# A change to a kernel

A Trainium2 kernel in Tile. Each change is traced through the code before it is run; then its result is given, and at the end why.

## The inputs

From the reference program:

~~~python
D_MODEL = 1024
BATCH = 1
SEQ = 512
DEPTH = 2
CHUNK = 64
N_MIXERS = 2
N_LAYERS_A = (DEPTH + 1) // 2
N_LAYERS_B = DEPTH // 2
A_HEADS = 8
A_HEAD_DIM = 64
A_V_DIM = 2 * A_HEAD_DIM
Q_BLOCK = 128
T5_BUCKETS = 32
T5_MAX_DIST = 1024
B_HEADS = 16
B_HEAD_DIM = D_MODEL // B_HEADS
LEFT_CHUNKS = 8
BAND = (LEFT_CHUNKS + 1) * CHUNK
MAX_REL = 256
N_EXPERTS = 16
N_GROUPS = 4
E_PER_GROUP = N_EXPERTS // N_GROUPS
TOPK_GROUPS = 1
TOP_K = 2
D_FF_EXPERT = 512
NORM_EPS = 1e-6
NEG_INF = -1e30
kernel_name = "hybrid_diffattn_chunkattn_grouped_moe"
_drawn_inputs = setup_inputs
def setup_inputs(seed: int = 0) -> dict:
    key = jax.random.key(seed)
    ks = jax.random.split(key, 24)
    D, F, E = D_MODEL, D_FF_EXPERT, N_EXPERTS
    nrm = lambda k, shape, s: jax.random.normal(k, shape, jnp.float32) * s
    gain = lambda k, shape: 1.0 + 0.02 * jax.random.normal(k, shape, jnp.float32)
    return {
        "x": nrm(ks[0], (BATCH, SEQ, D), 1.0),
        "c": nrm(ks[1], (BATCH, D), 1.0),
        "ada_w": nrm(ks[2], (DEPTH, D, 6 * D), 0.5 * D ** -0.5),
        "ada_b": nrm(ks[3], (DEPTH, 6 * D), 0.01),
        "norm_mix_g": gain(ks[4], (DEPTH, D)),
        "norm_ffn_g": gain(ks[5], (DEPTH, D)),
        "t5_bias": nrm(ks[6], (T5_BUCKETS, A_HEADS), 0.2),
        "a_w_qkv": nrm(ks[7], (N_LAYERS_A, D, 3 * D), D ** -0.5),
        "a_q_gain": gain(ks[8], (N_LAYERS_A, A_HEAD_DIM)),
        "a_k_gain": gain(ks[9], (N_LAYERS_A, A_HEAD_DIM)),
        "a_lambda": nrm(ks[10], (N_LAYERS_A, 4, A_HEAD_DIM), 0.1),
        "a_subln_g": gain(ks[11], (N_LAYERS_A, A_V_DIM)),
        "a_w_o": nrm(ks[12], (N_LAYERS_A, D, D), D ** -0.5),
        "b_w_qkv": nrm(ks[13], (N_LAYERS_B, D, 3 * D), D ** -0.5),
        "b_q_gain": gain(ks[14], (N_LAYERS_B, B_HEAD_DIM)),
        "b_k_gain": gain(ks[15], (N_LAYERS_B, B_HEAD_DIM)),
        "b_rel_bias": nrm(ks[16], (N_LAYERS_B, B_HEADS, 2 * MAX_REL + 1), 0.2),
        "b_w_o": nrm(ks[17], (N_LAYERS_B, D, D), D ** -0.5),
        "router_w": nrm(ks[18], (D, E), D ** -0.5),
        "router_bias": nrm(ks[19], (E,), 0.01),
        "moe_w_gate": nrm(ks[20], (DEPTH, E, D, F), D ** -0.5),
        "moe_w_up": nrm(ks[21], (DEPTH, E, D, F), D ** -0.5),
        "moe_w_down": nrm(ks[22], (DEPTH, E, F, D), F ** -0.5),
    }
def setup_inputs(seed=0):
    import zlib
    import numpy as np
    out = dict(_drawn_inputs(seed))
    spreads = {}
    factors = {'norm_mix_g': 4.612,
     'a_q_gain': 7.605,
     'a_k_gain': 5.93,
     'a_subln_g': 3.519,
     'b_q_gain': 8.0,
     'b_k_gain': 8.0,
     'b_rel_bias': 4.97}
    for name, (base, spread) in spreads.items():
        noise = np.random.default_rng([zlib.crc32(name.encode()), seed]).standard_normal(out[name].shape)
        drawn = base * np.exp(spread * noise) if base else spread * noise
        out[name] = __import__('jax').numpy.asarray(drawn.astype(out[name].dtype))
    for name, factor in factors.items():
        out[name] = (out[name] * factor).astype(out[name].dtype)
    return out
~~~

## The kernel

This version passes the check below. Parts that the changes do not touch are left out, as marked.

~~~python
import math
from contextlib import ExitStack
from itertools import islice
import numpy as np
import concourse.bass as bass
import concourse.tile as tile
from concourse import mybir
from concourse._compat import with_exitstack
F32 = mybir.dt.float32
F32R = mybir.dt.float32r
BF = mybir.dt.bfloat16
F16 = mybir.dt.float16
# ... lines 13 to 18 left out
D = 1024
S = 512
NT = S // 128
# ... lines 22 to 31 left out
class Ring:
    def __init__(self, nc, pool, tag, bufs):
        self.nc, self.pool, self.tag, self.bufs = nc, pool, tag, bufs
        self.todo, self.ready, self.live = [], [], []
# ... lines 36 to 38 left out
    def pump(self):
        while len(self.live) < self.bufs and self.todo:
# ... lines 41 to 45 left out
            self.todo.pop(0)
# ... lines 47 to 52 left out
    def take(self):
        return self.ready.pop(0)
    def done(self, t):
# ... lines 56 to 58 left out
        while self.live and self.live[0][1]:
            self.live.pop(0)
        self.pump()
def run_streams(streams):
    live = [[g, float(tot), 0.0] for g, tot in streams]
    while live:
# ... lines 65 to 78 left out
):
    nc = tc.nc
    V, A, P, G = nc.vector, nc.scalar, nc.tensor, nc.gpsimd
# ... lines 82 to 85 left out
    ringp = ctx.enter_context(tc.tile_pool(name="ring", bufs=1))
# ... lines 87 to 97 left out
    def bg_step(n=1, q=None):
        for _ in range(n):
            v = q if q is not None else fin_bg or bg
            if v:
                v.pop(0)()
# ... lines 103 to 117 left out
    def rsqrt_g(n, src, scale, eps):
# ... lines 119 to 123 left out
        for _ in range(3):
# ... lines 125 to 153 left out
    A.activation(cth, ccol, AF.Exp, scale=-1.0)
    V.tensor_scalar(cth, cth, 1.0, None, op0=OP.add)
# ... lines 156 to 158 left out
    ring = Ring(nc, ringp, "ring", R_A)
# ... lines 160 to 187 left out
    def mixer_items(l):
        items = []
        for n in range(len(BLOCKS)):
            new = [ada_item(*al.pop(0)) for _ in range(ada_after[l][n])]
# ... lines 192 to 195 left out
    ring.add([ada_item0(0, i) for i in range(4)] + [w_item(0, BLOCKS[0])] + [ada_item0(1, i) for i in range(4)]
             + mixer_items(0))
# ... lines 198 to 201 left out
    def square(t, nb, sq):
        A.activation(sq, xs[:, t, 512 * nb:512 * nb + 512], AF.Square, accum_out=ssq[:, t, nb:nb + 1])
# ... lines 204 to 209 left out
    V.tensor_scalar(ident, jp, 0.0, None, op0=OP.is_equal)
    before = const.tile([128, 128], F16)
    V.tensor_scalar(before, jp, 0.0, None, op0=OP.is_gt)
# ... lines 213 to 216 left out
    slot1 = const.tile([128, 128], BF)
# ... lines 218 to 223 left out
    aux = const.tile([128, NT, NE, 5], BF)
# ... lines 225 to 254 left out
    def gains(rws, lamb, lpr):
# ... lines 256 to 261 left out
        A.activation(lam2[:, 2:4], lam2[:, 0:2], AF.Exp)
# ... lines 263 to 267 left out
    wsp = ctx.enter_context(tc.tile_pool(name="wsp", bufs=4))
    def split_half(raw, k, scale=None, eng=V, later=None):
        s = slice(1024 * k, 1024 * k + 1024)
        hi = wsp.tile([128, 1024], F32R, tag="whi", name="whi")
        lo = wsp.tile([128, 1024], F32R, tag="wlo", name="wlo")
# ... lines 273 to 275 left out
        A.activation(hi, raw[:, s], AF.Copy)
        if later is None:
            eng.tensor_sub(lo, raw[:, s], hi.bitcast(F32))
        else:
            later.append(lambda: eng.tensor_sub(lo, raw[:, s], hi.bitcast(F32)))
        return hi, lo
# ... lines 282 to 330 left out
    def cols_first(h):
        cols(0, mod_ps[2], [(n, h, 2 * h + n) for n in (1, 0)])
        if h:
            mod_ps.pop(0)
# ... lines 335 to 343 left out
    def ada_next(l, g, j, acc):
        if ada_tot:
            ada_tot.pop()()
# ... lines 347 to 355 left out
        for k in range(2):
# ... lines 357 to 359 left out
            elif k:
                A.activation(acc[k], w, AF.Copy, scale=cj)
# ... lines 362 to 368 left out
    def ada_end(l, g):
        mr = mod_ps[1]
        V.tensor_add(mr, mod_ps.pop(0), mr)
        at = (((1, 2), (0, 0)), ((2, 2),), ((3, 0),))[g]
# ... lines 373 to 389 left out
    def mixer(l, on_half, on_x, before_tail, tail_side, first):
        stk, st = ExitStack(), ExitStack()
        attk = stk.enter_context(tc.tile_pool(name="attk", bufs=1))
        att = st.enter_context(tc.tile_pool(name="att", bufs=1))
# ... lines 394 to 401 left out
        xn = [htp.tile([128, D], F32, tag="big", name="big", bufs=4) for _ in range(NT)]
# ... lines 403 to 405 left out
        for t, b in enumerate(xn):
            if t % 2:
                A.activation(b, xs[:, t, :], AF.Copy, scale=rs[:, t:t + 1])
            else:
                V.tensor_scalar(b, xs[:, t, :], rs[:, t:t + 1], None, op0=OP.mult)
        while first_low:
            first_low.pop(0)()
        if l == 0:
            v0, v1 = (att.tile([128, NT * 256], F32, tag="v", name="v", bufs=2) for _ in range(2))
# ... lines 415 to 439 left out
        def acc_j(j):
            wh, wl = cur[j // 4]
            w = slice(256 * (j % 4), 256 * (j % 4) + 256)
            for t in range(NT):
                for i, (a, b) in enumerate(((hT_hi, wh), (hT_lo, wh), (hT_hi, wl))):
                    P.matmul(acc[t][:, :256], a[:, j, 128 * t:128 * t + 128], b[:, w],
                             start=(j == 0 and i == 0), stop=(j == 7 and i == 2))
        def turn_j(j):
# ... lines 448 to 452 left out
            A.activation(hT_hi[:, j, :], b, AF.Identity, scale=sj, bias=bj)
            if j % 2:
                A.activation(f, b, AF.Identity, scale=sj, bias=bj)
# ... lines 456 to 486 left out
        for t in range(NT):
            A.activation(raw0[:, t, :], acc[t][:, :256], AF.Copy)
# ... lines 489 to 517 left out
        def post_qk(i, q, raw):
            sq = htp.tile([128, NT, 256], F32, tag="big", name="big", bufs=4)
            A.activation(sq, raw, AF.Square)
# ... lines 521 to 529 left out
        def wo_split(q, nb):
# ... lines 531 to 533 left out
            if nb == 1:
                ring.done(wo_raw.pop(q))
        def wo_block():
# ... lines 537 to 540 left out
            for nb in range(2):
                ns = slice(512 * nb, 512 * nb + 512)
                for t2 in range(0, NT, 2):
                    banks = [bank("mm", 2) for _ in range(2)]
                    for q in range(3):
                        hi, lo = wo_parts[q, nb]
                        ohi, olo = oT[q]
                        for t, ps in zip((t2, t2 + 1), banks):
                            ts_ = slice(128 * t, 128 * t + 128)
                            k = 0
                            for j in range(2):
                                w = slice(512 * j, 512 * j + 512)
                                for a, b in ((ohi, hi), (olo, hi), (ohi, lo)):
# ... lines 554 to 560 left out
                            if pe_bg and n_y % 3 == 0:
                                pe_bg.pop(0)()
# ... lines 563 to 568 left out
        def main_block(n):
# ... lines 570 to 573 left out
            parts, _ = state["cur"]
            nxt = load_split(n + 1) if n + 1 < 12 else None
            adas = [ada_list.pop(0) for _ in range(ada_after[l][n])]
# ... lines 577 to 589 left out
            def tick():
# ... lines 591 to 593 left out
                if pe_bg and n_y in (3, 6, 9):
                    pe_bg.pop(0)()
                if side and n_y >= slots_[-len(side)] and n_y in slots_:
                    side.pop(0)()
# ... lines 598 to 600 left out
            for t in range(NT):
                ts_ = slice(128 * t, 128 * t + 128)
                if kind == "qkv":
                    ps = bank("mm", 2)
                    k = 0
                    for j in range(8):
                        hi, lo = parts[j // 4]
                        w = slice(256 * (j % 4), 256 * (j % 4) + 256)
                        for a, b in ((hT_hi, hi), (hT_lo, hi), (hT_hi, lo)):
                            P.matmul(ps[:, :256], a[:, j, ts_], b[:, w], start=(k == 0), stop=(k == 23))
                            k += 1
                            if k == 24:
                                A.activation(raw[:, t, :], ps[:, :256], AF.Copy)
# ... lines 614 to 616 left out
                else:
                    ohi, olo = oT[q]
                    for nb in range(2):
# ... lines 620 to 622 left out
                        hi, lo = parts[nb]
                        for j in range(2):
                            w = slice(512 * j, 512 * j + 512)
                            for a, b in ((ohi, hi), (olo, hi), (ohi, lo)):
# ... lines 627 to 636 left out
            while side:
                side.pop(0)()
            while pe_bg and kind == "wo":
                pe_bg.pop(0)()
# ... lines 641 to 648 left out
        def flush_post():
# ... lines 650 to 652 left out
            i, q, raw = state.pop("post")
            tiles = []
            for pr in range(2):
                hi, lo = (att.tile([128, S], F32R, tag=f"{'qk'[i]}T{n}", name=f"{'qk'[i]}T{n}", bufs=3 - i)
                          for n in "hl")
# ... lines 658 to 660 left out
                if i == 0:
                    h, m = (v.rearrange("p (t i) -> p t i", i=128) for v in (hi, lo))
                    A.activation(h, flip(b), AF.Copy, scale=gain[:, l, :])
                    V.scalar_tensor_tensor(m, flip(b), gain[:, l, :], h.bitcast(F32), op0=OP.mult, op1=OP.subtract)
                else:
                    A.activation(hi, b, AF.Copy)
                    V.tensor_sub(lo, b, hi.bitcast(F32))
                tiles.append((hi, lo))
# ... lines 669 to 675 left out
        def att_stream(q):
# ... lines 677 to 679 left out
            def scores(pr, qt):
# ... lines 681 to 683 left out
                pst = [bank("s", 2) for _ in range(2)]
# ... lines 685 to 691 left out
                for m in range(2):
                    T = Tt[2 * q + pr, 0 if l == 0 else m]
# ... lines 694 to 697 left out
                    A.activation(p[:, :nk], p[:, :nk], AF.Exp, scale=-1.0, bias=st_[:, m:m + 1],
# ... lines 699 to 718 left out
            def turn(pr, qt, pl):
                nk = 128 * (qt + 1)
                r = []
                for m, p in enumerate(pl):
# ... lines 723 to 727 left out
                    if m == 0:
                        A.activation(pT[:, :nk], b[:, :nk], AF.Copy)
# ... lines 730 to 747 left out
            def finish_a(pr):
# ... lines 749 to 751 left out
                on = att.tile([128, 4, 128], F32, tag="on", name="on", bufs=1)
                A.activation(on, ob[pr], AF.Copy)
                s4 = small.tile([128, 4], F32, tag="s4", name="s4")
                osq = small.tile([128, 128], F16, tag="osq", name="osq", bufs=1)
                for t in range(NT):
                    A.activation(osq, on[:, t, :], AF.Square, accum_out=s4[:, t:t + 1])
# ... lines 758 to 760 left out
                    fin_bg.append(lambda t=t: V.scalar_tensor_tensor(
                        on[:, t, :], on[:, t, :], r4[:, t:t + 1], subg, op0=OP.mult, op1=OP.mult))
                return on
            def parts_o(ohi, olo, pr, b):
                oh_ = ohi[:, pr, :].rearrange("p (t i) -> p t i", i=128)
                A.activation(oh_, flip(b), AF.Copy)
                V.tensor_sub(olo[:, pr, :].rearrange("p (t i) -> p t i", i=128), flip(b), oh_.bitcast(F32))
            def finish_b(ohi, olo, pr, on):
                if on is None:
                    return
                bg_step(len(fin_bg), fin_bg)
                b = bank("tr", 2)
                for t in range(NT):
                    P.transpose(b[:, 128 * t:128 * t + 128], on[:, t, :], ident)
                parts_o(ohi, olo, pr, b)
            state["finish_b"] = finish_b
            steps = [(pr, qt) for pr in range(2) for qt in range(NT)]
            scored, turned_, fin = {}, {}, state.pop("fin", None)
            wait = 3 if q < 3 else 2
            for i in range(len(steps) + 3):
                if i - 1 in scored:
                    pr, qt, pl, st_ = scored[i - 1]
                    scored[i - 1] = pr, qt, weigh(pr, qt, pl, st_)
                if fin:
                    wait -= 1
                    if wait == 0:
                        finish_b(*fin)
                        fin = None
                if i - 3 in turned_:
                    pr, qt, pT = turned_.pop(i - 3)
                    values(pr, qt, pT)
                    if qt == NT - 1:
                        fin, wait = (ohi, olo, pr, finish_a(pr)), 3
                if i - 2 in scored:
                    pr, qt, pl = scored.pop(i - 2)
                    turned_[i - 2] = pr, qt, turn(pr, qt, pl)
                if i < len(steps):
                    pr, qt = steps[i]
                    if qt == 0:
                        load_T(2 * q + pr + 1)
                    scored[i] = scores(pr, qt)
                yield 1.0
            state["fin"] = fin
        def att_cost():
            return 11.0
        idx = {b: n for n, b in enumerate(BLOCKS)}
        groups = []
        for q in range(4):
            groups.append([idx["qkv", i, q] for i in range(3)])
        groups.append([idx["wo", 0, 0]])
        load_T(0)
        groups[0] = groups[0][1:]
        post_qk(0, 0, raw0)
        for n, ns in enumerate(groups):
            main = main_stream(ns)
            held = 7 if l == 0 and n == 4 else 0
            streams = [(islice(main, 24 - held) if held else main, 4 * 2600.0 * (3 * (1.15 if l else 0.95) if n == 4 else len(ns)))]
            if 1 <= n <= 4:
                streams.append((att_stream(n - 1), att_cost()))
            if n == 3:
                while ada_tot:
                    ada_tot.pop()()
                while l and pe_bg:
                    pe_bg.pop(0)()
                state["g1"] = att.tile([128, D], F32, tag="g1", name="g1", bufs=1)
                G.dma_start(state["g1"], bc_row(modd, l * 6 * D + 2 * D, D))
            run_streams(streams)
            for _ in main:
                pass
            flush_post()
            if n == 4:
                state["finish_b"](*state.pop("fin"))
            if n == 3:
                hst.close()
                state["o"] = before_tail()
        st.close()
        return stk, main_stream([idx["wo", 0, 3]])
    UNITS = [(v,) for v in range(NS + NL)]
    for i in range(NP):
        UNITS.insert(NS + 2 * i, (NS + NL + i, NE - 1 - i))
# ... lines 841 to 847 stand in the diff
        def gu(w, v, h):
            return lambda: (v < NS or "t" in ids) and [src(w, v).rearrange("o (h p j) f -> p (o h) j f", p=128, j=4)[:, h]]
        def dn(v, h):
            return lambda: (v < NS or "t" in ids) and [src(moe_w_down, v).rearrange("o (p h d) f -> p (o h) d f", p=128, h=2)[:, h]]
        it = []
        for u in range(NU + 1):
            up, down = [], []
            if u < NU:
                k = "raw" if u in TWO else "gu"
# ... lines 857 to 863 stand in the diff
    first = None
    for l in range(2):
        tp, mst, rst = (ExitStack() for _ in range(3))
        hs = dram.tile([S, D], F32, name=f"hs{l}")
        xb = dram.tile([S, D], F32, name=f"xb{l}")
        srw = small.tile([128, NE], F32, tag="srw", name="srw", bufs=2)
        rstd = small.tile([128, NT], F32, tag="rstd", name="rstd", bufs=2)
        T = {}
        def before_tail():
            T["y"] = mst.enter_context(tc.tile_pool(name="yrows", bufs=1, side="right"))
            T["ring"] = Ring(nc, mst.enter_context(tc.tile_pool(name="mring", bufs=1, side="right")), "mring", R_M)
            T["ss"] = small.tile([128, NT, 2], F32, tag="ssx", name="ssx")
            ring.add([a for _, a, w in items if w == 0])
            T["ring"].add([a for _, a, w in items if w == 1])
            if l == 0:
                ring.add([w_item(1, BLOCKS[0])] + mixer_items(1))
            return T["y"]
        split_q, down_q, open_ = [], [], []
        ids, rows_of = {}, {}
        def expert(v):
            if v not in rows_of:
                rows_of[v] = nc.values_load(ids["t"][0:1, v:v + 1], engines=[mybir.EngineType.SP], min_val=0, max_val=NE - 1)
            return rows_of[v]
        items = weights_items(l, ids, expert)
        pieces = list(items)
        def ring_of(w):
            return (ring, T["ring"], T.get("ring2"))[w]
        def pass_on():
            while pieces and pieces[0][0] == "dn":
                r = ring_of(pieces.pop(0)[2])
                down_q.append((r, r.take()))
        def split_next(eng=V, later=None):
            if open_:
                r, raw = open_.pop()
                split_q.append(split_half(raw, 1, eng=eng, later=later))
                if later is None:
                    r.done(raw)
                else:
                    later.append(lambda: r.done(raw))
                return
            pass_on()
            if pieces and pieces[0][0] == "gu":
                r = ring_of(pieces.pop(0)[2])
                raw = r.take()
                split_q.append(split_half(raw, 0, eng=eng, later=later))
                open_.append((r, raw))
        def raw_next():
            pass_on()
            k, _, w = pieces.pop(0)
            assert k == "raw"
            return ring_of(w), ring_of(w).take()
        late = []
        def on_start():
            p = T["p"]
            T["rwa"] = p.tile([128, 8, 32], F32, name="rwa")
            V.tensor_mul(T["rwa"], rw, mcol[:, l, 3, :, None].to_broadcast([128, 8, 32]))
            m = p.tile([128, NE, 8], F32, name="rwm")
            V.tensor_mul(m.rearrange("p e j -> p j e"), rw[:, :, 0:NE], mcol[:, l, 2, :, None].to_broadcast([128, 8, NE]))
            V.tensor_reduce(srw, m, axis=AX.X, op=OP.add)
            T["lg"] = bank("o", 1)
        def on_half(t, nb, ps):
            A.activation(ps, xs[:, t, 512 * nb:512 * nb + 512], AF.Square, accum_out=T["ss"][:, t, nb:nb + 1])
        def on_cols(t, k):
            if k == 0:
                T["hT"] = T["p"].tile([128, 8, 128], F32, name="hTr", tag="hTr", bufs=1)
            b = bank("tr", 2)
            for j in range(4):
                P.transpose(b[:, 128 * j:128 * j + 128], xs[:, t, 512 * k + j:512 * k + 512:4], ident)
            if t == NT - 1:
                A.activation(T["hT"][:, 4 * k:4 * k + 4, :], b, AF.Copy)
            else:
                V.tensor_copy(T["hT"][:, 4 * k:4 * k + 4, :], b)
        def on_row(t):
            last = t == NT - 1
            for o in rsqrt1(T["ss"][:, t, 0:1], T["ss"][:, t, 1:2], rstd[:, t:t + 1], V if last else G):
                o()
            h = T["p"].tile([128, D], F32, tag="h", name="h", bufs=3)
            def rows():
                A.activation(h, xs[:, t, :], AF.Copy, scale=rstd[:, t:t + 1])
                nc.sync.dma_start(hs[128 * t:128 * t + 128, :], h)
# ... lines 944 to 955 left out
        def on_x(t, nb):
            if t + nb == 0:
                on_start()
            elif nb:
# ... lines 960 to 963 left out
                if t < NT - 1:
                    T.pop("keep")()
# ... lines 966 to 968 left out
            if t == NT:
                on_router(NT - 1)
                T["lsb"] = T["p"].tile([128, 128], F32, name="lsb")
                A.activation(T["lsb"], T["lg"][:, 0:128], AF.Copy)
                late.pop(0)()
        ast, tail = mixer(l, on_half, on_x, before_tail, 2 * [lambda: split_next(G)], first)
        T["ring2"] = Ring(nc, rst.enter_context(tc.tile_pool(name="mring2", bufs=1, side="right")), "mring2", R_N)
        T["ring2"].add([a for _, a, w in items if w == 2])
        T["p"] = tp.enter_context(tc.tile_pool(name="trans", bufs=1, side="right"))
        for _ in tail:
# ... lines 979 to 987 left out
        A.activation(sc, sc, AF.Exp, scale=-1.0)
# ... lines 989 to 995 left out
        V.tensor_scalar(sc, sc, 1.0, None, op0=OP.add)
# ... lines 997 to 1029 left out
        V.tensor_scalar(top, rk, 2.0, None, op0=OP.is_lt)
# ... lines 1031 to 1042 left out
        idx = rt.tile([128, NU], I32, name="idx")
        idx2 = rt.tile([128, NP], I32, name="idx2")
        wsl = rt.tile([128, NU], F32, name="wsl")
        oneh = {}
        def slot_rows(u, dt=BF):
            if dt == BF:
                o = oneh[u] = rt.tile([128, NT, 128], BF, tag="oneh", name="oneh", bufs=5)
            else:
                o = oneh[-u] = mp.tile([128, NT, 128], F32, tag="oneh32", name="oneh32")
# ... lines 1052 to 1066 left out
        def slots(u, i=True, w=True):
# ... lines 1068 to 1082 left out
            if u in TWO:
                k = TWO.index(u)
                V.tensor_scalar(idx2[:, k:k + 1], b[:, 0:1], upper, None, op0=OP.add)
            g = mp.tile([128, NR, 3], F32, tag="wg", name="wg")
# ... lines 1087 to 1102 left out
        slots(0, w=False)
        gather(0)
        sst.close()
        mp = mst.enter_context(tc.tile_pool(name="moe", bufs=1))
# ... lines 1107 to 1152 left out
        PAIR = (NU - 2, NU - 1)
        spread = {}
        def pair_cols(e):
# ... lines 1156 to 1158 left out
            spread[e] = mp.tile([128, NT, 128], F32R, tag=f"spread{e - PAIR[0]}", name="spread")
            A.activation(spread[e], b, AF.Copy)
        hgT, gps, ups, he, heT = {}, {}, {}, {}, {}
        def turned(src, k):
            b = bank("tr", 2)
            for j in range(4):
                P.transpose(b[:, 128 * j:128 * j + 128], src[:, 512 * k + j:512 * k + 512:4], ident)
            return b
        def t_row(b, i, f):
            A.activation(f, b[:, 128 * (i % 4):128 * (i % 4) + 128], AF.Identity,
                         scale=mcol[:, l, 3, i:i + 1], bias=mcol[:, l, 2, i:i + 1])
        def t_parts(src, step=4):
            hi = mp.tile([128, 8, 128], F32R, tag="hgTh", name="hgTh")
            lo = mp.tile([128, 8, 128], F32R, tag="hgTl", name="hgTl")
            for k in range(2):
                b = turned(src, k)
                f = mp.tile([128, 4, 128], F32, tag="hgTf", name="hgTf")
                for j in range(0, 4, step):
                    r, s = slice(j, j + step), slice(4 * k + j, 4 * k + j + step)
                    for i in range(j, j + step):
                        t_row(b, 4 * k + i, f[:, i, :])
                    A.activation(hi[:, s, :], f[:, r, :], AF.Copy)
                    V.tensor_sub(lo[:, s, :], f[:, r, :], hi[:, s, :].bitcast(F32))
            return hi, lo
        def t_whole(src):
            f = mp.tile([128, 8, 128], F32, tag="hgTh", name="hgTw")
            for k in range(2):
                b = turned(src, k)
                for j in range(4):
                    t_row(b, 4 * k + j, f[:, 4 * k + j, :])
            return f
        def t_unit(u):
            src = hgs[u % HG]
            return t_parts(src) if len(UNITS[u]) == 1 else t_whole(src)
        def t_mid(src, pool):
            d = pool.tile([128, 4, 128], F32, tag="heT", name="heT")
            A.activation(d, turned(src, 0), AF.Copy)
            return d
        def three(o, lh, ll, wh, wl, first, last):
            for i, (a, b) in enumerate(((lh, wh), (ll, wh), (lh, wl))):
                P.matmul(o, a, b, start=(first and i == 0), stop=(last and i == 2))
        def pair(b, lhs, w, first, last):
            for h in range(2):
                s = slice(64 * h, 64 * h + 64)
                P.matmul(b[s, :], lhs[:, s], w[h], start=first, stop=last)
        def half(lhs, tag):
            b = bank(tag, 2)
            if not isinstance(lhs, tuple):
                for k in range(2):
                    ws = [raw_next() for _ in range(2)]
                    for j in range(4):
                        pair(b, lhs[:, 4 * k + j, :], [w[:, 512 * j:512 * j + 512] for _, w in ws],
                             k == 0 and j == 0, k == 1 and j == 3)
                    for r, w in ws:
                        r.done(w)
                return b
            while len(split_q) < 2:
                split_next()
            for k in range(4):
                wh, wl = split_q.pop(0)
                for j in range(2):
                    w = slice(512 * j, 512 * j + 512)
                    three(b, lhs[0][:, 2 * k + j, :], lhs[1][:, 2 * k + j, :], wh[:, w], wl[:, w],
                          k == 0 and j == 0, k == 3 and j == 1)
                split_next()
            return b
        def act1(g, pool, tag="th", bufs=2):
            t = pool.tile([128, FF], F32, tag=tag, name="th", bufs=bufs)
            A.activation(t, g, AF.Tanh, scale=0.5)
            V.scalar_tensor_tensor(t, t, 1.0, g, op0=OP.add, op1=OP.mult)
            return t
        def act2(t, u, pool):
            V.scalar_tensor_tensor(t, t, 0.5, u, op0=OP.mult, op1=OP.mult)
            return t
        def evac_y(w, banks, y):
            for nb in range(2):
                s = slice(512 * nb, 512 * nb + 512)
                V.scalar_tensor_tensor(y[:, s], banks[nb], w, g2[:, s], op0=OP.mult, op1=OP.mult)
            return y
        def overflow():
            cv = nc.values_load(flag[0:1, 0:1], min_val=-128, max_val=S)
            with tc.If(cv > 0):
                with tc.tile_pool(name="ovf", bufs=1) as op_:
                    gate_weights()
                    pe4 = op_.tile([128, NT], F32, name="pe4")
                    rm = op_.tile([128, 1], F32, name="rm")
# ... lines 1245 to 1251 stand in the diff
                    wbuf = [mp.tile([128, 512], F32, tag=f"spread{i}", name="wbuf") for i in range(2)]
                    G.memset(hgo, 0.0)
                    with tc.For_i(0, NE, 1) as ev:
                        V.tensor_copy(pe4, posm[:, :, bass.ds(ev, 1)])
                        V.tensor_scalar(rm, less[:, bass.ds(ev, 1)], -128.0, None, op0=OP.add)
                        V.tensor_scalar(pe4, pe4, rm, None, op0=OP.add)
                        V.tensor_copy(ax4, aux[:, :, bass.ds(ev, 1), :])
                        wsrc = [w[l, bass.ds(ev, 1)].rearrange("o (h p j) f -> p (o h) j f", p=128, j=4)
                                for w in (moe_w_gate, moe_w_up, moe_w_down)]
                        def piece(i, j, nb):
                            w = wbuf[(j + nb) % 2]
                            nc.sync.dma_start(w, wsrc[i][:, j // 4, j % 4, 512 * nb:512 * nb + 512])
                            return w
                        with tc.For_i(0, NT, 1):
                            for t in range(NT):
                                V.tensor_scalar(oho[:, t, :], slot1, pe4[:, t:t + 1], None, op0=OP.is_equal)
                            slot_sums(oho, ax4, ixo, wso)
                            G.indirect_dma_start(out=hgo, out_offset=None, in_=hs,
                                                 in_offset=bass.IndirectOffsetOnAxis(ap=ixo, axis=0),
                                                 bounds_check=S - 1, oob_is_err=False)
                            for k in range(2):
                                b = turned(hgo, k)
                                for i in range(4 * k, 4 * k + 4):
                                    t_row(b, i, hTo[:, i, :])
                            gb, ub = bank("mm", 2), bank("s", 2)
                            for i, bb in enumerate((gb, ub)):
                                for j in range(8):
                                    P.matmul(bb, hTo[:, j, :], piece(i, j, 0), start=(j == 0), stop=(j == 7))
                            heo = act2(act1(gb, mp, "hgTf", 1), ub, mp)
                            heTo = t_mid(heo, mp)
                            ob = [bank("o", 1), bank("ada", 1)]
                            for j in range(4):
                                for nb in range(2):
                                    P.matmul(ob[nb], heTo[:, j, :], piece(2, j, nb), start=(j == 0), stop=(j == 3))
                            scatter(ixo, evac_y(wso, ob, yo))
                            V.tensor_scalar(pe4, pe4, -128.0, None, op0=OP.add)
        def load_rows():
            for t in range(NT):
                nc.sync.dma_start(xs[:, t, :], xb[128 * t:128 * t + 128, :])
        TILES = [(t, nb) for nb in range(2) for t in range(NT)]
        ysplit, cb = {}, {}
        def split_y(e, banks):
            y = T["y"].tile([128, D], F32, tag="y", name="y", bufs=2)
            hi = wsp.tile([128, D], F32R, tag="whi", name="whi")
            lo = wsp.tile([128, D], F32R, tag="wlo", name="wlo")
            for nb in range(2):
                s = slice(512 * nb, 512 * nb + 512)
                V.scalar_tensor_tensor(y[:, s], banks[nb], wsl[:, e:e + 1], g2[:, s], op0=OP.mult, op1=OP.mult)
                A.activation(hi[:, s], y[:, s], AF.Copy)
                V.tensor_sub(lo[:, s], y[:, s], hi[:, s].bitcast(F32))
            ysplit[e] = (hi, lo)
        def combine(e, tiles):
            for c in tiles:
                t, nb = c
                if e == PAIR[0]:
                    n = TILES.index(c) // 2
                    cb[c] = bank(("mm", "s", "tr", "o" if c == TILES[6] else "ada")[n], 2 if n < 3 else 1)
                for k in range(2):
                    P.matmul(cb[c], spread[e][:, t, :], ysplit[e][k][:, 512 * nb:512 * nb + 512],
                             start=(e == PAIR[0] and k == 0), stop=(e == PAIR[1] and k == 1))
        def next_slots(e):
            if e + 2 < PAIR[0]:
                slots(e + 2)
            if e + 2 < NU:
                gather(e + 2)
            if e in (4, 6):
                slots(PAIR[e // 2 - 2])
            if e in (5, 7):
                pair_cols(PAIR[e // 2 - 2])
        T.pop("keep")()
        G.dma_start(g2, bc_row(modd, l * 6 * D + 5 * D, D))
        keep_busy(4)
        places()
        low = []
        split_next(later=low)
        split_next(later=low)
        overflow()
        order_experts()
        slot_rows(1)
        slots(1, w=False)
        gather(1)
        for o in low:
            o()
        hgT[0] = t_parts(hgs[0], 2)
        gate_weights()
        moved(posm[:, :, NS:], NT)
        for e in range(NU + 1):
            if e and e + 2 < PAIR[0]:
                slot_rows(e + 2)
            if e in (4, 6):
                slot_rows(PAIR[e // 2 - 2])
            if e in (5, 7):
# ... lines 1344 to 1363 stand in the diff
            if e + 1 < NU:
                hgT[e + 1] = t_unit(e + 1)
            if 0 < e <= NS:
                slots(e - 1, i=False)
            if not e:
                next_slots(e)
                continue
            if e == NU:
                combine(PAIR[0], TILES[:6])
            pass_on()
# ... lines 1374 to 1379 stand in the diff
                b = bank("o" if nb == 0 else "ada", 1)
                w = slice(512 * nb, 512 * nb + 512)
                for j, (wh, wl) in enumerate(parts):
                    three(b, hT_[1][:, j, :], hT_[2][:, j, :], wh[:, w], wl[:, w], j == 0, False)
                for j in range(len(parts), 4):
                    c = slice(D * (j % 2) + 512 * nb, D * (j % 2) + 512 * nb + 512)
                    if two:
                        pair(b, hT_[0][:, j, :], [v[:, c] for _, v in raws[2 * (j // 2):2 * (j // 2) + 2]], j == 0, j == 3)
                    else:
                        P.matmul(b, hT_[0][:, j, :], raws[j // 2 - len(raws)][1][:, c], start=(j == 0), stop=(j == 3))
                yb2.append(b)
            for r, wd in raws:
                r.done(wd)
            while len(split_q) < 4 and (open_ or pieces and pieces[0][0] != "raw"):
                split_next()
            next_slots(e)
            if e - 1 in PAIR:
                split_y(e - 1, yb2)
            else:
                y = T["y"].tile([128, D], F32, tag="y", name="y", bufs=2)
                evac_y(wsl[:, e - 1:e], yb2, y)
                if two:
                    scatter(idx[:, e - 1:e], y, 64)
                    scatter(idx2[:, TWO.index(e - 1):TWO.index(e - 1) + 1], y)
                else:
                    scatter(idx[:, e - 1:e], y)
            if e == NU - 2:
                load_rows()
        combine(PAIR[0], TILES[6:])
        for c in TILES:
            combine(PAIR[1], [c])
            t, nb = c
            s = slice(512 * nb, 512 * nb + 512)
            V.tensor_add(xs[:, t, s], xs[:, t, s], cb.pop(c))
            if l == 0:
                square(t, nb, mp.tile([128, 512], F32, tag="th", name="sq", bufs=2))
            else:
                nc.sync.dma_start(out.rearrange("b (t p) d -> p (b t) d", p=128)[:, t, s], xs[:, t, s])
        first = first_parts() if l == 0 else None
        rst.close()
        mst.close()
def _t5_onehot():
    rel = np.arange(RELW) - S
    nb, mx = 16, 8
    n = np.abs(rel)
    nf = np.maximum(n, 1).astype(np.float32)
    large = mx + (np.log(nf / np.float32(mx)) / np.float32(math.log(1024 / mx)) * np.float32(nb - mx)).astype(np.int32)
    b = np.where(rel > 0, nb, 0) + np.where(n < mx, n, np.minimum(large, nb - 1))
    return (np.arange(32)[:, None] == b[None, :]).astype(np.float32)
_INS = ["x", "c", "ada_w", "ada_b", "norm_mix_g", "norm_ffn_g", "t5_bias",
        "a_w_qkv", "a_q_gain", "a_k_gain", "a_lambda", "a_subln_g", "a_w_o",
        "b_w_qkv", "b_q_gain", "b_k_gain", "b_rel_bias", "b_w_o",
        "router_w", "router_bias", "moe_w_gate", "moe_w_up", "moe_w_down"]
_OUTS = [((1, S, D), "float32")]
def kernel(**inputs):
    import concourse.bacc as _bacc
    import concourse.tile as _tile
    from concourse.bass_utils import run_bass_kernel_spmd as _run
    nc = _bacc.Bacc("TRN2", target_bir_lowering=False, num_devices=1)
    arrays, args = {}, []
    ins = dict(inputs)
    ins["t5_onehot"] = _t5_onehot()
    for name in _INS + ["t5_onehot"]:
        a = np.ascontiguousarray(ins[name])
        arrays[f"in_{name}_dram"] = a
        args.append(nc.dram_tensor(f"in_{name}_dram", a.shape, mybir.dt.from_np(a.dtype),
                                   kind="ExternalInput").ap())
    for i, (shape, dtype) in enumerate(_OUTS):
        args.append(nc.dram_tensor(f"out_{i}_dram", shape, mybir.dt.from_np(np.dtype(dtype)),
                                   kind="ExternalOutput").ap())
    with _tile.TileContext(nc) as tc:
        trunk_kernel(tc, *args)
    r = _run(nc, [arrays], core_ids=[0])
    return r.results[0]["out_0_dram"]
~~~

## The check

Each version is built for the chip and then run in the instruction-level simulator with its race detector on. The run must end, and the outputs must be finite and agree with the reference within bounds. A version can fail by a data race, a semaphore race, a deadlock, NaN or inf, wrong values, a read of memory that it has not written, or a refusal by the build. The simulator fills memory that was never written with NaN and refuses most reads of bytes that still belong to an earlier tile. Tile gives a tile its slot at its first write; tiles of one tag take their slots in the order in which the code first writes them, while other ready work may be reordered; a deadlock over slots is found when the kernel is built.

## Change 1, to the kernel above

~~~diff
--- before.py
+++ after.py
@@ -841,7 +841,7 @@
     NU = len(UNITS)
     TWO = [u for u in range(NU) if len(UNITS[u]) == 2]
     def n_split(u):
-        return 1 if u and u not in TWO else 0
+        return 2 if u and u not in TWO else 0
     def weights_items(l, ids, expert):
         def src(w, v):
             return w[l, v:v + 1] if v < NS else w[l, bass.ds(expert(v), 1)]
@@ -857,7 +857,7 @@
                 up = [(k, gu(w, v, h)) for w in (moe_w_gate, moe_w_up) for h in range(2) for v in UNITS[u]]
             if u:
                 down = [("gu" if h < n_split(u - 1) else "dn", dn(v, h)) for h in range(2) for v in UNITS[u - 1]]
-            it += up[:4] + down[:1] + up[4:] + down[1:] if u in TWO else up + down
+            it += up[:4] + down + up[4:] if u in TWO else up + down
         n = R_A + R_M + R_N
         return [(k, a, 0 if i % n < R_A else 1 if i % n < R_A + R_M else 2) for i, (k, a) in enumerate(it)]
     R_M, R_N = 5, 4
@@ -1245,7 +1245,7 @@
                     ax4 = op_.tile([128, NT, 5], BF, name="ax4")
                     ixo = op_.tile([128, 1], I32, name="ixo")
                     wso = op_.tile([128, 1], F32, name="wso")
-                    oho = mp.tile([128, NT, 128], BF, tag="heTh", name="oho")
+                    oho = mp.tile([128, NT, 128], BF, tag="heTl", name="oho")
                     hgo = T["y"].tile([128, D], F32, tag="y", name="hgo", bufs=2)
                     yo = mp.tile([128, D], F32, tag="hgTl", name="yo")
                     hTo = yo.rearrange("p (j i) -> p j i", i=128)
@@ -1344,20 +1344,22 @@
                 slot_rows(PAIR[e // 2 - 2], F32)
             if e < NU:
                 g = half(hgT[e], "mm")
-                if pieces and pieces[0][0] == "gu" and e in TWO:
-                    split_next()
-                    split_next()
+                if e in TWO:
+                    for _ in range(2 * n_split(e - 1)):
+                        split_next()
                 th = act1(g, mp)
             if not e:
                 slot_rows(2)
             if e:
-                f = t_mid(he.pop(e - 1), mp)
-                heT[e - 1] = [f]
                 if n_split(e - 1):
-                    hi, lo = (mp.tile([128, 2, 128], F32R, tag=f"heT{n}", name=f"heT{n}") for n in "hl")
-                    A.activation(hi, f[:, 0:2, :], AF.Copy)
-                    V.tensor_sub(lo, f[:, 0:2, :], hi.bitcast(F32))
-                    heT[e - 1] += [hi, lo]
+                    b = turned(he.pop(e - 1), 0)
+                    hi = mp.tile([128, 4, 128], F32R, tag="heT", name="heTh")
+                    lo = mp.tile([128, 4, 128], F32R, tag="heTl", name="heTl")
+                    A.activation(hi, b, AF.Copy)
+                    V.tensor_sub(lo, b, hi.bitcast(F32))
+                    heT[e - 1] = [None, hi, lo]
+                else:
+                    heT[e - 1] = [t_mid(he.pop(e - 1), mp)]
             if e < NU:
                 u = half(hgT[e], "s")
                 he[e] = act2(th, u, mp)
@@ -1374,6 +1376,8 @@
             two = len(UNITS[e - 1]) == 2
             hT_ = heT.pop(e - 1)
             raws = [down_q.pop(0) for _ in range(4 if two else 2 - n_split(e - 1))]
+            while len(split_q) < 2 * n_split(e - 1):
+                split_next()
             parts = [split_q.pop(0) for _ in range(2 * n_split(e - 1))]
             yb2 = []
             for nb in range(2):
~~~

### Trace

1. The diff, hunk by hunk.
 - `n_split` gives 2 instead of 1 for a single unit other than 0. Unit 0 and units in `TWO` stay at 0.
 - `weights_items`: for `u in TWO` the whole `down` list goes between `up[:4]` and `up[4:]`. Ring assignment by `i % n` is unchanged.
 - `oho` moves from tag `heTh` to `heTl`.
 - In the loop, a unit in `TWO` calls `split_next` `2 * n_split(e - 1)` times after the gate half.
 - `t_mid` gives way, for split units, to `hi` (tag `heT`) and `lo` (tag `heTl`), both `[128, 4, 128]`, read from a `tr` bank.
 - A fill loop stands before `parts` is popped.

2. Space. Before, per partition: `heT` 4·128·4 = 2048 bytes, `heTh` 2·128·4 = 1024, `heTl` 1024, total 4096. After: `heT` 2048, `heTl` 2048, `heTh` gone, total 4096. `oho` is 4·128·2 = 1024 bytes and fits `heTl`. The total is unchanged.

3. Piece order, single after single (units e-1 and e). Where e-1 is split, the items are four `gu` (gate two, up two), then two `gu` for the down weight of e-1. Each raw gives two splits, so there are 4 gate, 4 up and 4 down. The tail side calls and `low` can put 4 splits in `split_q` before unit 0. `half` does one `split_q.pop(0)` and one `split_next()` for each of k = 0..3, which keeps the length. After the gate half the queue holds the 4 up splits; after the up half it holds the 4 down splits. `parts` takes exactly those. Had the queue started at 2, the new `while len(split_q) < 2 * n_split(e - 1)` would fetch the other two, with `gu` at the head, so it could not spin.

4. Piece order, `e in TWO` after a split single. During e-1 the next kind after its own pieces and down(e-2) is `raw`, so `split_next` is empty-handed there, and the queue is empty on entry to e. Gate half: `raw_next` four times. Then `2 * n_split(e - 1)` = 4 calls: raw A half 0, raw A half 1 and `r.done`, raw B half 0, raw B half 1 and `r.done`. `open_` is empty again, and the head is `raw` for `up[4:]`, so `assert k == "raw"` holds. `parts` then pops 4.

5. Piece order, other cases. For `TWO` after unit 0, `down` is two `dn`, the loop runs zero times, and `pass_on()` inside `raw_next` moves them to `down_q`; 2 are popped. For `TWO` after `TWO`, four `dn` are moved the same way. For a single after `TWO`, the four `dn` follow the eight splits and are passed on by the up half or by the explicit `pass_on()`. At e = NU with a single last unit the two `gu` were split at the end of e = NU-1. No count comes out short.

6. Do `dn` pieces starve a ring that frees only from `self.live[0]`? The window is n = R_A + 5 + 4 items, at least 10 with any R_A of 1 or more. Four `dn` plus four later raws span 8 items, so the raws are already live. Split singles release their raws sooner than before. This closes.

7. Operand match in the down product. The raw layout `(p h d) f` with h = 2, d = 2 puts row 4p + 2h + d in split number 2h + d. `turned(src, 0)` takes `src[:, j:512:4]`, column 4p + j, into block j. `enumerate(parts)` therefore pairs part j with `hT_[1][:, j, :]`, for j = 0..3. `raws` is empty for split singles, and `range(4, 4)` runs no trip. For unit 0, `heT` is `[f]`, `raws` has 2 entries, and `j // 2 - 2` gives -2, -2, -1, -1. Values agree.

8. New operands. ScalarE reads PSUM `b` and writes SBUF `hi` as F32R. VectorE reads `b` as its only PSUM tensor plus `hi` from SBUF, which fits the Trainium skill's PSUM page limit of one PSUM tensor input. The subtraction depends on `hi`, so the two reads of that bank are ordered and cannot collide. `b` is flat `[128, 512]` where `lo` and `hi` are `[128, 4, 128]`. The same mix is used by `A.activation(d, turned(src, 0), AF.Copy)` and by `V.tensor_copy(T["hT"][...], b)`, but for a two-input op no printed line shows it. The element counts agree at 512; whether the builder compares dimensions is not printed, which leaves a small residual risk.

9. The accumulation group. The call is `three(b, ..., j == 0, False)`, and the closing `stop=(j == 3)` belonged to the raw path, which now runs no trip. So no matmul of a split unit's down group carries `stop`. Does that damage the sum? The start flag is on j = 0, i = 0, so the bits of the bank are cleared once and the other 11 matmuls accumulate. The Trainium skill's PSUM page says that the last flag behaves as a plain accumulate and has no observable effect, and that a synchronised read in the middle of a group is allowed. The next group in `o` or `ada` starts with its own clear. Values stand; a builder check on unclosed groups is not visible.

10. Slots of `whi`/`wlo`, 4 each. In the loop no more than 4 splits are outstanding in code order (steps 3 and 4), and refills follow the matmuls that consumed the earlier parts. The tight place is the end: if the last unit is single, e = NU-1 refills 4 splits for down(NU-1), then `split_y(NU-2)` writes a fifth `whi`. It was the third before. Does it lock?
 - The fifth waits for the down matmuls of e = NU. Those need `hi`/`lo` from `he[NU-1]`, the four splits, and banks `o` and `ada`.
 - The banks are released by the two `V.scalar_tensor_tensor(y[:, s], banks[nb], ...)` of `split_y`, which write the `y` slot, not `whi`.
 - `turned` at e = NU takes its `tr` bank before `combine(PAIR[0], TILES[:6])` takes both, so the waiting combine does not block it.
 - The combine uses `mm`, `s`, `tr`; `o` and `ada` go to `TILES[6:]` only after the loop.
 So the down matmuls need nothing from the waiting tile, and ready work may be scheduled ahead of the blocked `A.activation(hi[:, s], ...)` and of the combine. The cost is some stall, with no cycle.

11. `heT` and `heTl` with one buffer. `hi` of e is first written after the down matmuls of e-1 in code, the last readers of the previous tile. `oho` is last read inside the overflow block, before the first `lo`. Both close.

12. Weighing. Counts, layouts, space and ring windows agree. The riskiest new access is the fifth `whi` tile in `split_y`, closed by the bank reads that do not touch it and by the code order of `tr`. Two residual doubts concern unseen checks: the mixed dimensions of `V.tensor_sub(lo, b, ...)` and the group without `stop`. Neither changes a value by what is printed. The forecast is a pass.

Verdict before the run: it passes the check (chance of passing: 72 in 100).

### Result

The version deadlocked.

~~~text
DeadlockException: Deadlock detected!
Tile whi_6604 (needed by I-6607, InstActivation from kernel.py::1300) is waiting for a slot of tag 'whi' (without tag= or offset=, a tile's tag is its name) of pool 'wsp' (bufs=4); all of that tag's slots are held by whi_6587, whi_6591, whi_6595, whi_6599.
Tile ring_6774 (needed by I-6775, InstDMACopy from kernel.py::50) is waiting for a slot of tag 'ring' (without tag= or offset=, a tile's tag is its name) of pool 'ring' (bufs=3); all of that tag's slots are held by ring_6305, ring_6328, ring_6364.
If the tiles on a line above must be live at the same time, raise bufs= for their tag or give some of them another tag.
  line 1454, in kernel: with _tile.TileContext(nc) as tc:
~~~

## Trying a fix

In the message, `whi_6604`, needed at line 1300 (`A.activation(hi[:, s], y[:, s], AF.Copy)` in `split_y`), finds four slots held. Those are the splits for the last down product, filled at e = NU-1 because `n_split` now gives 2. Their last readers are the matmuls of e = NU, whose `heT` parts come from a later ScalarE copy; likely the waiting ScalarE write holds that copy back, contrary to step 10. `ring_6774` is likely a consequence in the next layer's loads. Merely delaying two splits fails: `ysplit[PAIR[0]]` lives until `TILES[6:]`, whose banks need the down product, and its two-bank order keeps all four parts live. The repair converts `y` after that product; five buffers would instead cost 8192 more bytes per partition.

~~~diff
--- before.py
+++ after.py
@@ -1293,9 +1293,14 @@
         def split_y(e, banks):
             y = T["y"].tile([128, D], F32, tag="y", name="y", bufs=2)
+            for nb in range(2):
+                s = slice(512 * nb, 512 * nb + 512)
+                V.scalar_tensor_tensor(y[:, s], banks[nb], wsl[:, e:e + 1], g2[:, s], op0=OP.mult, op1=OP.mult)
+            ysplit[e] = y
+        def y_parts(e):
+            y = ysplit[e]
             hi = wsp.tile([128, D], F32R, tag="whi", name="whi")
             lo = wsp.tile([128, D], F32R, tag="wlo", name="wlo")
             for nb in range(2):
                 s = slice(512 * nb, 512 * nb + 512)
-                V.scalar_tensor_tensor(y[:, s], banks[nb], wsl[:, e:e + 1], g2[:, s], op0=OP.mult, op1=OP.mult)
                 A.activation(hi[:, s], y[:, s], AF.Copy)
                 V.tensor_sub(lo[:, s], y[:, s], hi[:, s].bitcast(F32))
@@ -1371,6 +1376,4 @@
                 next_slots(e)
                 continue
-            if e == NU:
-                combine(PAIR[0], TILES[:6])
             pass_on()
             two = len(UNITS[e - 1]) == 2
@@ -1410,5 +1413,7 @@
             if e == NU - 2:
                 load_rows()
-        combine(PAIR[0], TILES[6:])
+        for e in PAIR:
+            y_parts(e)
+        combine(PAIR[0], TILES)
         for c in TILES:
             combine(PAIR[1], [c])
~~~

At e = NU-1 only `y` is written, freeing both banks, so four `whi` tiles suffice until the last down matmuls; the two conversions then follow them. The two `y` tiles fit bufs=2 and no space is added. All eight combine banks come after the last transpose and evacuation, and each sum keeps its order. Remaining risks are a hidden slot wait in the next layer and an unseen build check on the unclosed down groups. A pass is likely. Chance of passing: 81 in 100.

The patched version stopped with an error in the simulator.

~~~text
RuntimeError: Attempt to read from psum tensor o_4847 but that data is in the middle of an accumulation group. 
~~~

### A second try, on top of the first

The first fault is gone: the build no longer reports a `whi` deadlock, and the simulator now reaches a fault that it hid. The message names `o_4847`, a PSUM tile read in the middle of an accumulation group. Tag `o` is the nb = 0 bank of the down product, read by `evac_y` or `split_y`. For a split unit `parts` has four entries, each passed to `three(..., j == 0, False)`, so 12 matmuls carry one start and no stop. The closing `stop=(j == 3)` stands in `range(len(parts), 4)`, now `range(4, 4)`, which runs no trip. The change of `n_split` from 1 to 2 set this off. Step 9 noticed the missing stop but discounted the check. The final `three` must close both the `o` and `ada` groups.

~~~diff
--- before.py
+++ after.py
@@ -1388,5 +1388,5 @@
                 w = slice(512 * nb, 512 * nb + 512)
                 for j, (wh, wl) in enumerate(parts):
-                    three(b, hT_[1][:, j, :], hT_[2][:, j, :], wh[:, w], wl[:, w], j == 0, False)
+                    three(b, hT_[1][:, j, :], hT_[2][:, j, :], wh[:, w], wl[:, w], j == 0, j == 3)
                 for j in range(len(parts), 4):
                     c = slice(D * (j % 2) + 512 * nb, D * (j % 2) + 512 * nb + 512)
~~~

For split units `three` sets stop only at j = 3, i = 2, the last of the 12 matmuls, and the same line serves nb = 0 and 1, so both banks close before being read. Unit 0 and pairs have no parts and keep their stop at j = 3. `half` and `combine` already close their groups. No count, slot or sum changes; the remaining risk is a later simulator fault or race that this stop hid. Chance of passing: 88 in 100.

The patched version passed the check.

The run confirms that the two patches together pass; the patched version was not run on a chip. Moving the conversion and the combine together behind the last down product cures the deadlock; no run tries either move alone. The last edit only quiets the check: the last flag has no observable effect on the chip. Given up is `combine(PAIR[0], TILES[:6])` ahead of the last down product. The edge "likely the waiting ScalarE write" guesses at the scheduler; no run isolates it.

## Why change 1 failed

For the slots, the rule that decides is a count under a fixed order: `split_y` at e = NU-1 asked for a fifth live tile against `bufs=4`, and the reads that free the other four are written later, with every engine held to the written order by `tc.manual_schedule()`. Neither the message nor the runs name the edge that held the down matmuls back: the ScalarE write that waits, or the combine ahead of them on the tensor engine, may be it. Before the change `n_split` was 1, so two splits were held there and `split_y` took the third slot.

The second rule is the simulator's: a PSUM group opened as here must have its stop before it is read. The raw path's `stop=(j == 3)` supplied it while two of the four blocks stayed raw. The Trainium skill's PSUM page gives the last flag no observable effect, so there the sum is the same without it.

On a chip. The build stops while the instructions are being ordered, so no program exists and nothing reaches a chip.

The trace in hindsight. Step 10 went wrong. It found the exact place, "a fifth `whi`. It was the third before", then closed it with "ready work may be scheduled ahead of the blocked `A.activation(hi[:, s], ...)` and of the combine". Reordering was taken for granted, but under this kernel's `tc.manual_schedule()` every engine issues its instructions in the order written, so nothing on ScalarE steps past the blocked write. Step 12 repeated this by closing the tile with bank reads; free banks do not free `whi` slots.

Step 9 found the missing stop and judged the values by the chip's rule, which holds. It left the check's own rule as a doubt, and step 12 weighed that doubt only by whether it changes a value. The check refuses such a read all the same.

Step 8's doubt over mixed dimensions did not decide the result: the patched version passed with the same subtraction. The counts of step 3 hold.

To carry over. When a change prefetches more tiles of a tag, count the live ones at every other user of that tag, near the end of the loop above all. If the count exceeds `bufs`, the releasing reads are written after the blocked write, and the engines are held to the written order, as by `tc.manual_schedule()` here, take a deadlock as likely: reads that need work behind the blocked write on its engine cannot get past it. When a loop loses its trips, see which flag its last trip carried: a PSUM group opened as here and read without its stop fails the check even where the chip's sum would stand.
